# A hybrid layer of attention, RWKV scan and routed experts

A Trainium2 kernel in raw Bass, and a series of changes to it. Each change is traced through the code, then its result is given.

The layer runs as a chain of functions: norm and transpose, projections, memory and neighbourhood attention, the RWKV path, the output projection, routing and experts. The functions take SBUF, PSUM and semaphores from an `ExitStack`, open a `Block`, and give each engine in use its own instruction stream; buffers are reused as the stacks close. `counter` adds 1 to each new semaphore from gpsimd, so waits on these have the form `n + ONE`, and an `nc.all_engine_barrier()` stands between those increments and the printed `Block` openings; `dma_counter` leaves a semaphore at 0. `experts` walks 31 blocks of 128 rows: Pool loads token indices and gathers rows into two slots of `x`, PE transposes and multiplies, and ACT and DVE move the results. Between `out_projection` and the router, Pool clears the semaphores so that the later functions start from 0.

## The inputs

The reference program's inputs, by name, type and shape:

~~~text
x: float32 [1, 1024, 1024]
mem: float32 [1, 256, 1024]
attn_norm_w: float32 [1, 1024]
w_in: float32 [1, 1024, 2944]
na_q_norm_w: float32 [1, 64]
na_k_norm_w: float32 [1, 64]
na_rpb: float32 [1, 8, 15, 31]
rw_mu_prev: float32 [1, 1152]
rw_mu_next: float32 [1, 1152]
rw_w0: float32 [1, 2, 256]
rw_w2: float32 [1, 2, 64, 256]
rw_a0: float32 [1, 2, 256]
rw_a2: float32 [1, 2, 64, 256]
rw_g2: float32 [1, 128, 256]
rw_k_k: float32 [1, 256]
rw_k_a: float32 [1, 256]
rw_r_k: float32 [1, 4, 64]
rw_ln_w: float32 [1, 256]
rw_ln_b: float32 [1, 256]
mem_norm_w: float32 [1, 1024]
w_mem_kv: float32 [1, 1024, 512]
mem_q_norm_w: float32 [1, 64]
mem_k_norm_w: float32 [1, 64]
w_out: float32 [1, 1024, 1024]
ffn_norm_w: float32 [1, 1024]
moe_w_group: float32 [1, 1024, 4]
moe_b_group: float32 [1, 4]
moe_w_expert: float32 [1, 1024, 16]
moe_b_expert: float32 [1, 16]
moe_w_gate: float32 [1, 16, 1024, 512]
moe_w_up: float32 [1, 16, 1024, 512]
moe_w_down: float32 [1, 16, 512, 1024]
~~~

## The kernel

This version passes the check below. Parts that the changes do not touch are left out, as marked.

~~~python
from contextlib import ExitStack
from types import SimpleNamespace
import math
import concourse.bass as bass
from concourse import mybir
F32 = mybir.dt.float32
I32 = mybir.dt.int32
ALU = mybir.AluOpType
ACT = mybir.ActivationFunctionType
AX = mybir.AxisListType
ds = bass.ds
P = 128
D = 1024
KD = D // P
SEQ = 1024
TT = SEQ // P
NMEM = 256
HD = 64
GRID_W = 64
ROWS = SEQ // GRID_W
KH, KW = 8, 16
NA_PAIRS = 4
RW_PAIRS = 2
MEM_PAIRS = 2
C_Q, C_K, C_V, C_RW, C_MQ, C_ALL = 0, 4, 8, 12, 21, 23
RWC = C_MQ - C_RW
CHUNK = 64
NCH = SEQ // CHUNK
NEG = -1.0e30
NG, NE, FF = 4, 16, 512
KF = FF // P
NBLK = 31
RMS_EPS = 1e-6
GN_EPS = 64e-5
DECAY = math.exp(-0.5)
PCOLS = dict(attn_w=8, mem_w=8, naq_w=1, nak_w=1, mq_w=1, mk_w=1, mu_p=9, mu_n=9, w0=4, a0=4,
             k_k=2, k_a=2, r_k=2, ln_w=2, ln_b=2)
PCOL = {}
# ... lines 39 to 42 left out
NPC = _n
CCOLS = dict(ident=128, pair_ones=128, ones=128, before=128, fold=64, eps=1, gn_eps=1,
             l_mask_f=512, l_mask_b=512, x_mask_f=384, x_mask_b=384, iota=32, blk128=8, token=8)
CCOL = {}
# ... lines 47 to 50 left out
NCC = _n
ONE = 1
def counter(nc, stack, name):
    sem = stack.enter_context(nc.semaphore(name))
    nc.gpsimd.sem_inc(sem, ONE)
    return sem
def dma_counter(nc, stack, name):
    return stack.enter_context(nc.semaphore(name))
def window_start(r):
    return min(max(r - KH // 2, 0), ROWS - KH)
def norm_transpose(nc, s, src, tiles, dst, w_col, tag):
    with ExitStack() as c:
        xt = c.enter_context(nc.sbuf_tensor("nt_xt" + tag, [P, 2, D], F32))
        xn = c.enter_context(nc.sbuf_tensor("nt_xn" + tag, [P, 2, D], F32))
        sq = c.enter_context(nc.sbuf_tensor("nt_sq" + tag, [P, 2, D], F32))
        st = c.enter_context(nc.sbuf_tensor("nt_st" + tag, [P, 2, 4], F32))
        ps = c.enter_context(nc.psum_tensor("nt_ps" + tag, [P, 2, KD, P], F32))
# ... lines 68 to 77 left out
        def _(sp):
            with sp.Fori(0, tiles // 2) as i:
                for u in range(2):
                    sp.wait_ge(normed, i * 2 + ONE)
                    sp.dma_start(xt[:, u, :], src[ds(i * 2 + u, 1)].rearrange("a p d -> p (a d)")).then_inc(loaded[u], 16)
        @block.scalar
        def _(act):
            with act.Fori(0, tiles // 2) as i:
                for u in range(2):
                    act.wait_ge(loaded[u], i * 16 + 16 + ONE)
                    act.wait_ge(inv_ready, i * 2 + ONE)
                    act.activation(sq[:, u, :], xt[:, u, :], ACT.Square, accum_out=st[:, u, 0:1]).then_inc(sum_ready, 1)
                for u in range(2):
                    act.wait_ge(sum_ready, i * 2 + u + 1 + ONE)
                    act.activation(st[:, u, 1:2], st[:, u, 0:1], ACT.Sqrt, bias=s.eps, scale=1.0 / D).then_inc(std_ready, 1)
# ... lines 93 to 107 left out
        def _(pe):
            with pe.Fori(0, tiles // 2) as i:
                for u in range(2):
                    pe.wait_ge(normed, i * 2 + u + 1 + ONE)
                    pe.wait_ge(stored, i * 2 + ONE)
                    for k in range(KD):
                        mm = pe.transpose(ps[:, u, k, :], xn[:, u, k * P:(k + 1) * P], s.ident)
                    mm.then_inc(turned, 1)
def memory_kv(nc, s):
    with ExitStack() as c:
        w = c.enter_context(nc.sbuf_tensor("kv_w", [P, KD, 512], F32))
        ps = c.enter_context(nc.psum_tensor("kv_ps", [P, 4, 512], F32))
# ... lines 120 to 124 left out
        def _(sp):
            sp.dma_start(w[:, :, :], s.inp.w_mem_kv.rearrange("(k p) n -> p k n", p=P)).then_inc(loaded, 16)
        @block.tensor
        def _(pe):
            pe.wait_ge(loaded, 16 + ONE)
            for j in range(2):
                for k in range(KD):
                    mm = pe.matmul(ps[:, j, 0:NMEM], w[:, k, j * P:(j + 1) * P], s.memT[:, k, :],
                                   start=(k == 0), stop=(k == KD - 1))
                mm.then_inc(done, 1)
            for m in range(2):
                for k in range(KD):
                    mm = pe.matmul(ps[:, 2 + m, 0:256], s.memT[:, k, m * P:(m + 1) * P], w[:, k, 256:512],
                                   start=(k == 0), stop=(k == KD - 1))
                mm.then_inc(done, 1)
        @block.vector
        def _(dve):
            for j in range(2):
                dve.wait_ge(done, j + 1 + ONE)
                dve.tensor_copy(s.mkT[:, j, :], ps[:, j, 0:NMEM])
        @block.scalar
        def _(act):
            for m in range(2):
                act.wait_ge(done, m + 3 + ONE)
                act.activation(s.mv[:, m, :], ps[:, 2 + m, 0:256], ACT.Copy)
def projection(nc, s):
    with ExitStack() as c:
        w = c.enter_context(nc.sbuf_tensor("pj_w", [P, 2, KD, P], F32))
        ps = c.enter_context(nc.psum_tensor("pj_ps", [P, 2, 2, 512], F32))
# ... lines 154 to 161 left out
        def _(sp):
            def load(i, u):
                sp.wait_ge(done, i * 4 + ONE)
                sp.dma_start(w[:, u, :, :], w_in[:, :, ds((i * 2 + u) * P, P)]).then_inc(loaded[u], 16)
            with sp.Fori(0, C_ALL // 2) as i:
                load(i, 0)
                load(i, 1)
            load(C_ALL // 2, 0)
# ... lines 170 to 185 left out
        def _(act):
            def out(i, u):
                act.wait_ge(done, i * 4 + 2 * u + 1 + ONE)
                act.activation(s.proj[:, ds(i * 2 + u, 1), 0:512], ps[:, u, 0:1, :], ACT.Copy).then_inc(out0, 1)
            with act.Fori(0, C_ALL // 2) as i:
                out(i, 0)
                out(i, 1)
            out(C_ALL // 2, 0)
        @block.vector
        def _(dve):
            def out(i, u):
                dve.wait_ge(done, i * 4 + 2 * u + 2 + ONE)
                dve.tensor_copy(s.proj[:, ds(i * 2 + u, 1), 512:1024], ps[:, u, 1:2, :]).then_inc(out1, 1)
            with dve.Fori(0, C_ALL // 2) as i:
                out(i, 0)
                out(i, 1)
            out(C_ALL // 2, 0)
def bias_table(nc, s):
    rpb = s.inp.na_rpb
    row = 15 * GRID_W
    H = 8
# ... lines 207 to 230 left out
def attention(nc, s, memory):
# ... lines 232 to 235 left out
    G = ROWS
    nv = 0 if memory else ROWS - 1
    vb = -(-nv // 4)
    with ExitStack() as c:
        def sb(name, shape):
            return c.enter_context(nc.sbuf_tensor(f"at{tag}_{name}", shape, F32))
        def sem(name):
            return counter(nc, c, f"at{tag}_{name}")
# ... lines 244 to 258 left out
        ps_s = c.enter_context(nc.psum_tensor(f"at{tag}_ps_s", [P, 2, 512], F32))
        ps_t = c.enter_context(nc.psum_tensor(f"at{tag}_ps_t", [P, 2, 512], F32))
        ps_o = c.enter_context(nc.psum_tensor(f"at{tag}_ps_o", [P, 2, 512], F32))
        ps_n = c.enter_context(nc.psum_tensor(f"at{tag}_ps_n", [P, 2, 512], F32))
# ... lines 263 to 280 left out
        def _(sp):
            if not memory:
                with sp.Fori(0, NA_PAIRS) as j:
                    sp.wait_ge(biased, j * G + ONE)
                    sp.dma_start(tb[:, :], s.bias_dram.rearrange("(j a) c d k -> j (a c) (d k)", a=2)[ds(j, 1)]
                                 .rearrange("o p r -> p (o r)")).then_inc(bias_in, 16)
        @block.scalar
        def _(act):
            def body(j):
                act.activation(sq[:, 0:1, :], q_src(j), ACT.Square).then_inc(sq_ready, 1)
                act.activation(sq[:, 1:2, 0:klen], k_src(j), ACT.Square).then_inc(sq_ready, 1)
                if not memory:
                    act.wait_ge(v_turned, j * vb + ONE)
                    act.activation(vst[:, :].unsqueeze(1), s.proj[:, ds(C_V + j, 1), :], ACT.Copy).then_inc(v_copied, 1)
                for n in range(2):
                    ln = SEQ if n == 0 else klen
                    act.wait_ge(sum_ready, j * 2 + n + 1 + ONE)
                    act.wait_ge(inv_ready, j * 2 + ONE)
                    act.activation(std[:, n, 0:ln], ps_n[:, :, :].rearrange("p a b -> p (a b)")[:, 0:ln], ACT.Sqrt,
                                   bias=s.eps, scale=1.0 / HD).then_inc(std_ready, 1)
                for b in range(vb):
                    m = min(4, nv - 4 * b)
# ... lines 303 to 318 left out
        def _(dve):
            dve.memset(qbd[:, :, :], 0.0).then_inc(zeroed, 1)
            if memory:
                dve.memset(tb[:, :], 0.0).then_inc(zeroed, 1)
            dve.tensor_scalar(qn[:, :], s.par("mq_w" if memory else "naq_w", 1), HD ** -0.5, None, ALU.mult).then_inc(qscaled, 1)
            dve.wait_ge(qscaled, 1 + ONE)
            dve.wait_ge(zeroed, 2 if memory else 1 + ONE)
            def body(j):
                for n in range(2):
# ... lines 328 to 341 left out
                dve.scalar_tensor_tensor(out=kn[:, :].unsqueeze(1), in0=k_src(j), scalar=s.par("mk_w" if memory else "nak_w", 1),
                                         in1=inv[:, 1:2, 0:klen], op0=ALU.mult, op1=ALU.mult).then_inc(qk_ready, 1)
                if not memory:
                    dve.wait_ge(bias_in, j * 16 + 16 + ONE)
                for r in range(G + 3):
                    if r < G:
                        t0 = 0 if memory else (window_start(r) - r + KH - 1) * GRID_W
                        dve.wait_ge(scored, j * G + r + 1 + ONE)
                        dve.wait_ge(exped, j * G + max(r - 1, 0) + ONE)
                        dve.memset(nm[:, r % 2, 1:2], 0.0)
                        dve.tensor_tensor_reduce(ssb[:, r % 2, :], ps_s[:, r % 2, 0:nk], tb[:, t0:t0 + nk], -1.0, 3.0e38,
                                                 ALU.add, ALU.min, nm[:, r % 2, 0:1]).then_inc(biased, 1)
                    if 1 <= r <= G:
                        q = r - 1
                        dve.wait_ge(exped, j * G + q + 1 + ONE)
                        dve.reciprocal(rs[:, q % 2, 1:2], rs[:, q % 2, 0:1]).then_inc(inv_sum, 1)
                        dve.wait_ge(inv_sum, j * G + q + 1 + ONE)
                        dve.wait_ge(turned, j * G + max(q - 1, 0) + ONE)
                        dve.tensor_scalar(pn[:, q % 2, :], pr[:, q % 2, :], rs[:, q % 2, 1:2], None, ALU.mult).then_inc(normed, 1)
                    if r >= 3:
                        q = r - 3
# ... lines 363 to 370 left out
        def _(pe):
            def body(j):
# ... lines 373 to 388 left out
                for r in range(G + 2):
                    ks = 0 if memory else window_start(min(r, G - 1)) * GRID_W
                    if r < G:
                        pe.wait_ge(biased, j * G + max(r - 1, 0) + ONE)
                        pe.matmul(ps_s[:, r % 2, 0:nk], qbd[:, r, :], kn[:, ks:ks + nk], start=True, stop=True).then_inc(scored, 1)
                    if r == 1 and not memory:
                        pe.wait_ge(v_ready, j * vb + vb + ONE)
# ... lines 396 to 412 left out
def shift(nc, s):
    with ExitStack() as c:
        keep = c.enter_context(nc.sbuf_tensor("sh_keep", [P, RWC], F32))
# ... lines 416 to 419 left out
        def _(dve):
            dve.tensor_tensor(keep[:, :], s.par("mu_p", RWC), s.par("mu_n", RWC), ALU.add).then_inc(summed, 1)
            dve.wait_ge(summed, 1 + ONE)
            dve.tensor_scalar(keep[:, :], keep[:, :], -1.0, 1.0, ALU.mult, ALU.add).then_inc(kept, 1)
            for j in range(RWC):
                src, dst = s.proj[:, C_RW + j, :], s.proj[:, j, :]
                dve.wait_ge(scaled, j + 1 + ONE)
                dve.scalar_tensor_tensor(out=dst[:, 1:], in0=src[:, :-1], scalar=s.par("mu_p", RWC)[:, j:j + 1], in1=dst[:, 1:],
                                         op0=ALU.mult, op1=ALU.add).then_inc(mixed, 1)
                dve.wait_ge(mixed, 2 * j + 1 + ONE)
                dve.scalar_tensor_tensor(out=dst[:, :-1], in0=src[:, 1:], scalar=s.par("mu_n", RWC)[:, j:j + 1], in1=dst[:, :-1],
                                         op0=ALU.mult, op1=ALU.add).then_inc(mixed, 1)
        @block.scalar
        def _(act):
            act.wait_ge(kept, 1 + ONE)
            for j in range(RWC):
                act.activation(s.proj[:, j, :], s.proj[:, C_RW + j, :], ACT.Copy, scale=keep[:, j:j + 1]).then_inc(scaled, 1)
S_R, S_K, S_V, S_LW, S_LA, S_LG, S_PROD, S_BONUS = 0, 2, 4, 6, 7, 8, 9, 21
UNITS = [(d, p) for d in range(2) for p in range(RW_PAIRS)]
def prod(s, n):
    return s.proj[:, S_PROD + 4 * n:S_PROD + 4 * n + 4, :] if n < 3 else s.extra[:, 0:4, :]
def gates(nc, s):
    with ExitStack() as c:
        def sem(name):
            return counter(nc, c, "ga_" + name)
        tmp = c.enter_context(nc.sbuf_tensor("ga_tmp", [P, 12, SEQ], F32))
        go = s.mixT[:, 4, :]
        w2, a2, g2 = (s.mixT[:, 5, n * 256:(n + 1) * 256] for n in range(3))
        ps = c.enter_context(nc.psum_tensor("ga_ps", [P, 4, SEQ], F32))
        loaded, kk_scaled, act_in, grouped, taken = (sem(n) for n in ("loaded", "kk_scaled", "act_in", "grouped", "taken"))
        kk_steps, kd_steps, b_ready, go_ready, cum_steps = (sem(n) for n in ("kk_steps", "kd_steps", "b_ready", "go_ready", "cum"))
        exps, scaled_v, scaled_g, bonus_steps = (sem(n) for n in ("exps", "scaled_v", "scaled_g", "bonus"))
        nc.all_engine_barrier()
        block = c.enter_context(nc.Block())
        tanh_lw, sig_lg = s.proj[:, S_LW, :], s.proj[:, S_LG, :]
        def lw(n):
            return tmp[:, n, :]
        def a(n):
            return tmp[:, 4 + n, :]
        def kk(p):
            return tmp[:, 8 + p, :]
        def sq(p):
# ... lines 462 to 465 left out
        def _(sp):
            sp.dma_start(w2[:, :], s.inp.rw_w2.rearrange("d k n -> (d k) n")).then_inc(loaded, 16)
            sp.dma_start(a2[:, :], s.inp.rw_a2.rearrange("d k n -> (d k) n")).then_inc(loaded, 16)
            sp.dma_start(g2[:, :], s.inp.rw_g2).then_inc(loaded, 16)
        @block.tensor
        def _(pe):
# ... lines 472 to 491 left out
        def _(act):
            act.activation(tanh_lw, s.proj[:, S_LW, :], ACT.Tanh).then_inc(act_in, 1)
            act.activation(sig_lg, s.proj[:, S_LG, :], ACT.Sigmoid).then_inc(act_in, 1)
            for p in range(RW_PAIRS):
                act.wait_ge(kk_scaled, p + 1 + ONE)
# ... lines 497 to 503 left out
            for p in range(RW_PAIRS):
                act.wait_ge(grouped, p + 9 + ONE)
                act.activation(s.extra[:, 4 + p, :], ps[:, (8 + p) % 4, :], ACT.Copy).then_inc(taken, 1)
            for p in range(RW_PAIRS):
                act.wait_ge(grouped, p + 11 + ONE)
# ... lines 509 to 520 left out
        def _(dve):
# ... lines 522 to 538 left out
            for p in range(RW_PAIRS):
                dve.wait_ge(taken, 11 + p + ONE)
                dve.tensor_scalar(sq(p), sq(p), 1e-12, None, ALU.max).then_inc(kk_steps, 1)
                dve.wait_ge(kk_steps, 3 * p + 1 + ONE)
                dve.reciprocal(sq(p), sq(p)).then_inc(kk_steps, 1)
# ... lines 544 to 546 left out
            def scale(n):
                d, p = UNITS[n]
                dve.wait_ge(exps, 4 * n + 4 + ONE)
                dve.tensor_tensor(prod(s, n)[:, 0, :], prod(s, n)[:, 0, :], kk(p), ALU.mult).then_inc(scaled_v, 1)
                dve.tensor_tensor(prod(s, n)[:, 1, :], prod(s, n)[:, 1, :], s.proj[:, S_R + p, :], ALU.mult).then_inc(scaled_v, 1)
            dve.wait_ge(kk_steps, 6 + ONE)
            for n, (d, p) in enumerate(UNITS):
# ... lines 554 to 568 left out
        def _(pool):
            pool.wait_ge(kk_steps, 6 + ONE)
            pool.wait_ge(taken, 8 + ONE)
            for n, (d, p) in enumerate(UNITS):
                pool.tensor_tensor(prod(s, n)[:, 2, :], kk(p), a(n), ALU.mult).then_inc(b_ready, 1)
            pool.wait_ge(bonus_steps, 4 + ONE)
            pool.wait_ge(b_ready, 4 + ONE)
            for n in range(4):
                pool.wait_ge(exps, 4 * n + 3 + ONE)
                for j in (2, 3):
                    pool.tensor_tensor(prod(s, n)[:, j, :], prod(s, n)[:, j, :], a(n), ALU.mult).then_inc(scaled_g, 1)
def scan(nc, s):
    NU = len(UNITS)
    with ExitStack() as c:
        def sb(name, shape):
            return c.enter_context(nc.sbuf_tensor("sc_" + name, shape, F32))
        def sem(name):
            return counter(nc, c, "sc_" + name)
        bd = sb("bd", [P, NU, 5, P])
# ... lines 588 to 592 left out
        btv = sb("btv", [P, NU, 320])
        wu = sb("wu", [P, NU, 2, HD])
        st = sb("st", [P, NU, HD])
        ps = c.enter_context(nc.psum_tensor("sc_ps", [P, NU, 2, 512], F32))
        zeroed, packed, unpacked, seeded = (sem(n) for n in ("zeroed", "packed", "unpacked", "seeded"))
        prods, masked, sides = (sem(n) for n in ("products", "masked", "sides"))
        powed, pow_out, improved, inverse = (sem(n) for n in ("powed", "pow_out", "improved", "inverse"))
        crossed, cross_out = sem("crossed"), sem("cross_out")
        w_sum, w_out, u_sum, u_out, y_sum, y_out, s_out = (sem(n) for n in ("w_sum", "w_out", "u_sum", "u_out", "y_sum", "y_out", "s_out"))
        nc.all_engine_barrier()
        block = c.enter_context(nc.Block())
        yb = s.proj[:, 0:4, :].rearrange("p n (c v) -> p n c v", v=HD)
        def chunk_of(i, n):
            return i if UNITS[n][0] == 0 else i * -1 + (NCH - 1)
        @block.gpsimd
        def _(pool):
            pool.memset(bd[:, :, :, :], 0.0).then_inc(zeroed, 1)
            pool.wait_ge(zeroed, 1 + ONE)
            with pool.Fori(0, NCH) as i:
                pool.wait_ge(seeded, i * NU * 2 + ONE)
                for n, (d, p) in enumerate(UNITS):
                    tok = chunk_of(i, n) * CHUNK
                    pool.wait_ge(y_sum, i * NU + ONE)
                    for h in range(2):
                        p0, p1 = h * HD, (h + 1) * HD
                        pool.tensor_copy(bd[p0:p1, n, 0:4, p0:p1], prod(s, n)[p0:p1, :, ds(tok, CHUNK)]).then_inc(packed, 1)
                        pool.tensor_copy(bd[p0:p1, n, 4, p0:p1], s.proj[p0:p1, S_V + p, ds(tok, CHUNK)]).then_inc(packed, 1)
                pool.wait_ge(packed, i * NU * 4 + NU * 4 + ONE)
                for n in range(NU):
# ... lines 622 to 625 left out
        def _(pe):
            with pe.Fori(0, NCH) as i:
                def at(n, per=1):
                    return (i * NU + n) * per
                for n in range(NU):
# ... lines 631 to 639 left out
                    pe.transpose(ps[:, n, 1, 2 * P:3 * P], b[:, 3, :], s.ident)
                    pe.matmul(ps[:, n, 1, 3 * P:3 * P + HD], b[:, 4, :], s.fold, start=True, stop=True).then_inc(prods, 1)
                for n in range(NU):
                    pe.wait_ge(masked, at(n, 2) + 2 + ONE)
                    pe.matmul(ps[:, n, 0, 0:P], lm[:, n, 0:P], xm[:, n, 0:P], start=True, stop=True)
                    pe.matmul(ps[:, n, 0, P:2 * P], xm[:, n, 0:P], lm[:, n, 0:P], start=True, stop=True).then_inc(powed, 1)
                for step in range(3):
                    for n in range(NU):
# ... lines 648 to 660 left out
                for level in range(2):
                    for n in range(NU):
                        pe.wait_ge(improved, (i * NU * 4) + NU * (2 + level) + n + 1 + ONE)
                        pe.matmul(ps[:, n, 0, 0:P], xm[:, n, (level + 1) * P:(level + 2) * P], qq[:, n, 0, :],
                                  start=True, stop=True).then_inc(crossed, 1)
                    for n in range(NU):
                        pe.wait_ge(cross_out, (i * NU * 2) + NU * level + n + 1 + ONE)
# ... lines 668 to 687 left out
        def _(dve):
            dve.memset(st[:, :, :], 0.0).then_inc(s_out, 1)
            with dve.Fori(0, NCH) as i:
# ... lines 691 to 712 left out
                for n in range(NU):
                    ch = chunk_of(i, n)
                    dve.wait_ge(y_sum, at(n) + 1 + ONE)
                    dve.tensor_tensor(st[:, n, :], ps[:, n, 0, 2 * HD:3 * HD],
                                      s.ec[:, n, ds(ch, 1)].to_broadcast([P, HD]), ALU.mult).then_inc(s_out, 1)
                    dve.tensor_copy(yb[:, n, ds(ch, 1), :], ps[:, n, 1:2, 0:HD]).then_inc(y_out, 1)
        @block.scalar
# ... lines 720 to 741 left out
def rwkv_out(nc, s):
    with ExitStack() as c:
        def sem(name):
            return counter(nc, c, "ro_" + name)
        ybd = c.enter_context(nc.sbuf_tensor("ro_ybd", [P, RW_PAIRS, P], F32))
        yt = c.enter_context(nc.sbuf_tensor("ro_yt", [P, RW_PAIRS, SEQ], F32))
        ps = c.enter_context(nc.psum_tensor("ro_ps", [P, RW_PAIRS, 512], F32))
        pn = c.enter_context(nc.psum_tensor("ro_pn", [P, SEQ], F32))
        pb = c.enter_context(nc.psum_tensor("ro_pb", [P, SEQ], F32))
        zeroed, packed, turned, stored = (sem(n) for n in ("zeroed", "packed", "turned", "stored"))
        meaned, centred, squared, spread, rooted, bonus, steps = (sem(n) for n in ("mean", "centred", "sq", "var", "root", "bonus", "steps"))
        nc.all_engine_barrier()
        block = c.enter_context(nc.Block())
        yb = s.proj[:, 0:4, :].rearrange("p n (c v) -> p n c v", v=HD)
        root = s.proj[:, 9:11, :]
        sq = s.proj[:, 11:13, :]
        @block.gpsimd
        def _(pool):
            pool.memset(ybd[:, :, :], 0.0).then_inc(zeroed, 1)
            pool.wait_ge(zeroed, 1 + ONE)
            with pool.Fori(0, NCH) as i:
                for p in range(RW_PAIRS):
                    pool.wait_ge(turned, i * RW_PAIRS + ONE)
                    for h in range(2):
                        p0, p1 = h * HD, (h + 1) * HD
                        pool.tensor_tensor(ybd[p0:p1, p:p + 1, p0:p1], yb[p0:p1, p, ds(i, 1), :], yb[p0:p1, p + 2, ds(i, 1), :],
                                           ALU.add).then_inc(packed, 1)
        @block.tensor
        def _(pe):
            with pe.Fori(0, NCH) as i:
                for p in range(RW_PAIRS):
                    pe.wait_ge(packed, (i * RW_PAIRS + p) * 2 + 2 + ONE)
                    pe.wait_ge(stored, i * RW_PAIRS + ONE)
                    pe.matmul(ps[:, p, 0:HD], ybd[:, p, :], s.fold, start=True, stop=True).then_inc(turned, 1)
            for p in range(RW_PAIRS):
                pe.wait_ge(stored, NCH * RW_PAIRS + ONE)
                if p:
                    pe.wait_ge(rooted, p + ONE)
# ... lines 780 to 792 left out
        def _(act):
            with act.Fori(0, NCH) as i:
                for p in range(RW_PAIRS):
                    act.wait_ge(turned, i * RW_PAIRS + p + 1 + ONE)
                    act.activation(yt[:, p, ds(i * CHUNK, CHUNK)], ps[:, p, 0:HD], ACT.Copy).then_inc(stored, 1)
            for p in range(RW_PAIRS):
                act.wait_ge(centred, p + 1 + ONE)
                act.activation(sq[:, p, :], yt[:, p, :], ACT.Square).then_inc(squared, 1)
                act.wait_ge(spread, p + 1 + ONE)
                act.activation(root[:, p, :], pn[:, :], ACT.Sqrt, bias=s.gn_eps, scale=1.0 / HD).then_inc(rooted, 1)
        @block.vector
        def _(dve):
            for p in range(RW_PAIRS):
                dve.wait_ge(meaned, p + 1 + ONE)
                dve.wait_ge(stored, NCH * RW_PAIRS + ONE)
                dve.scalar_tensor_tensor(out=yt[:, p, :], in0=pn[:, :], scalar=-1.0 / HD, in1=yt[:, p, :], op0=ALU.mult, op1=ALU.add)\
                   .then_inc(centred, 1)
# ... lines 810 to 818 left out
                dve.scalar_tensor_tensor(out=yt[:, p, :], in0=yt[:, p, :], scalar=s.par("ln_b", 2)[:, p:p + 1], in1=v,
                                         op0=ALU.add, op1=ALU.add).then_inc(steps, 1)
                dve.wait_ge(steps, 4 * p + 4 + ONE)
                dve.tensor_tensor(s.mixT[:, 4 + p, :], yt[:, p, :], s.extra[:, 4 + p, :], ALU.mult)
def out_projection(nc, s):
    with ExitStack() as c:
        w = c.enter_context(nc.sbuf_tensor("op_w", [P, KD, D], F32))
        ps = c.enter_context(nc.psum_tensor("op_ps", [P, 4, 512], F32))
        loaded, x_in, done, added = (counter(nc, c, "op_" + n) for n in ("loaded", "x_in", "done", "added"))
        nc.all_engine_barrier()
        block = c.enter_context(nc.Block())
        @block.sync
        def _(sp):
            sp.dma_start(w[:, :, :], s.inp.w_out.rearrange("(k p) n -> p k n", p=P)).then_inc(loaded, 16)
            sp.dma_start(s.x1[:, :, :], s.inp.x.rearrange("(t p) n -> p t n", p=P)).then_inc(x_in, 16)
        @block.tensor
        def _(pe):
            pe.wait_ge(loaded, 16 + ONE)
            with pe.Fori(0, 2) as half:
                for t in range(TT):
                    pe.wait_ge(added, half * TT + max(t - 3, 0) + ONE)
                    for k in range(KD):
                        mm = pe.matmul(ps[:, t % 4, :], s.mixT[:, k, t * P:(t + 1) * P], w[:, k, ds(half * 512, 512)],
                                       start=(k == 0), stop=(k == KD - 1))
                    mm.then_inc(done, 1)
        @block.vector
        def _(dve):
            dve.wait_ge(x_in, 16 + ONE)
            with dve.Fori(0, 2) as half:
                for t in range(TT):
                    dve.wait_ge(done, half * TT + t + 1 + ONE)
                    x = s.x1[:, t, ds(half * 512, 512)]
                    dve.tensor_tensor(x, ps[:, t % 4, :], x, ALU.add).then_inc(added, 1)
def ffn_norm_router(nc, s):
    with ExitStack() as c:
        def sb(name, shape):
            return c.enter_context(nc.sbuf_tensor("fr_" + name, shape, F32))
        def sem(name):
            return counter(nc, c, "fr_" + name)
        sq = sb("sq", [P, D])
        h = sb("h", [P, 2, D])
        hT = sb("hT", [P, 2, KD, P])
        wf = sb("wf", [P, D])
        wr = sb("wr", [P, KD, NG + NE])
        br = sb("br", [P, NG + NE])
        st = sb("st", [P, 2, 4])
        ps = c.enter_context(nc.psum_tensor("fr_ps", [P, 2, KD, P], F32))
        pl = c.enter_context(nc.psum_tensor("fr_pl", [P, 2, 512], F32))
        loaded, sums, roots, invs, normed, turned, copied, logits, biased = (
            sem(n) for n in ("loaded", "sums", "roots", "invs", "normed", "turned", "copied", "logits", "biased"))
        rows_out = [sem("rows_out0"), sem("rows_out1")]
        nc.all_engine_barrier()
        block = c.enter_context(nc.Block())
        h_rows = s.h_dram.rearrange("(t p) n -> t p n", p=P)
        @block.sync
        def _(sp):
            sp.dma_start(wf[:, :], s.inp.ffn_norm_w.to_broadcast([P, D])).then_inc(loaded, 16)
            sp.dma_start(wr[:, :, 0:NG], s.inp.moe_w_group.rearrange("(k p) n -> p k n", p=P)).then_inc(loaded, 16)
            sp.dma_start(wr[:, :, NG:], s.inp.moe_w_expert.rearrange("(k p) n -> p k n", p=P)).then_inc(loaded, 16)
            sp.dma_start(br[:, 0:NG], s.inp.moe_b_group.to_broadcast([P, NG])).then_inc(loaded, 16)
            sp.dma_start(br[:, NG:], s.inp.moe_b_expert.to_broadcast([P, NE])).then_inc(loaded, 16)
            with sp.Fori(0, TT // 2) as i:
                for u in range(2):
                    sp.wait_ge(normed, i * 2 + u + 1 + ONE)
                    sp.dma_start(h_rows[ds(i * 2 + u, 1)].rearrange("o p n -> p (o n)"), h[:, u, :]).then_inc(rows_out[u], 16)
            sp.wait_ge(rows_out[0], 16 * TT // 2 + ONE)
            sp.wait_ge(rows_out[1], 16 * TT // 2 + ONE)
        @block.scalar
        def _(act):
            with act.Fori(0, TT // 2) as i:
                for u in range(2):
                    act.wait_ge(invs, i * 2 + ONE)
                    act.wait_ge(sums, i * 2 + u + ONE)
                    act.activation(sq[:, :].unsqueeze(1), s.x1[:, ds(i * 2 + u, 1), :], ACT.Square, accum_out=st[:, u, 0:1]).then_inc(sums, 1)
                for u in range(2):
                    act.wait_ge(sums, i * 2 + u + 1 + ONE)
                    act.activation(st[:, u, 1:2], st[:, u, 0:1], ACT.Sqrt, bias=s.eps, scale=1.0 / D).then_inc(roots, 1)
                for u in range(2):
                    act.wait_ge(turned, i * 2 + u + 1 + ONE)
                    act.wait_ge(logits, i * 2 + ONE)
                    act.activation(hT[:, u, :, :], ps[:, u, :, :], ACT.Copy).then_inc(copied, 1)
        @block.vector
        def _(dve):
# ... lines 902 to 932 left out
def routing(nc, s):
    with ExitStack() as c:
        def sb(name, shape, dt=F32):
            return c.enter_context(nc.sbuf_tensor("rt_" + name, shape, dt))
        def sem(name):
            return counter(nc, c, "rt_" + name)
# ... lines 939 to 955 left out
        ps = c.enter_context(nc.psum_tensor("rt_ps", [P, 2, 512], F32))
# ... lines 957 to 1026 left out
        def _(act):
            act.wait_ge(step, 7 + ONE)
            act.activation(t4b[:, :, :], t4b[:, :, :], ACT.Exp).then_inc(expd, 1)
            act.wait_ge(step, 24 + ONE)
            act.activation(e2v[:, :], e2v[:, :], ACT.Exp).then_inc(expd, 1)
        @block.tensor
        def _(pe):
            pe.wait_ge(stacked, 1 + ONE)
            flat = both[:, :, :].rearrange("p t e -> p (t e)")
            pe.matmul(ps[:, 0, 0:TT * NE], s.before, flat, start=True, stop=True)
            pe.matmul(ps[:, 1, 0:TT * NE], s.ones, flat, start=True, stop=True).then_inc(ranked, 1)
        @block.sync
        def _(sp):
            sp.wait_ge(zeroed, 1 + ONE)
            sp.dma_start(s.tok_dram.rearrange("(p n) o -> p (n o)", p=P), zeros[:, :]).then_inc(cleared, 16)
            sp.wait_ge(stacked, 2 + ONE)
            sp.dma_start(s.blk_dram, bei[0:1, :]).then_inc(blk_out, 16)
            sp.wait_ge(blk_out, 16 + ONE)
        @block.gpsimd
        def _(pool):
            pool.wait_ge(cleared, 16 + ONE)
            pool.wait_ge(tok_ready, 1 + ONE)
            pool.wait_ge(stacked, 3 + ONE)
            for k in range(2):
                for t in range(TT):
                    pool.indirect_dma_start(out=s.tok_dram, out_offset=bass.IndirectOffsetOnAxis(ap=s.slot[:, k, t:t + 1], axis=0),
                                            in_=toki[:, t:t + 1], in_offset=None).then_inc(scattered, 16)
            pool.wait_ge(scattered, 16 * 2 * TT)
def experts(nc, s):
    with ExitStack() as c:
        def sb(name, shape, dt=F32):
            return c.enter_context(nc.sbuf_tensor("ex_" + name, shape, dt))
        def sem(name):
            return counter(nc, c, "ex_" + name)
        wg = sb("wg", [P, 2, KD, FF])
        wu = sb("wu", [P, 2, KD, FF])
        wd = sb("wd", [P, 2, KF, D])
        idx = sb("idx", [P, 2], I32)
        x = sb("x", [P, 2, D])
        xT = sb("xT", [P, KD, P])
        sg = sb("sg", [P, FF])
        hid = sb("hid", [P, FF])
        hT = sb("hT", [P, KF, P])
        y = sb("y", [P, D])
        spare = sb("spare", [P, 1])
        be = sb("be", [1, 32], I32)
        pt = c.enter_context(nc.psum_tensor("ex_pt", [P, 2, 512], F32))
        ph = c.enter_context(nc.psum_tensor("ex_ph", [P, 512], F32))
        pg = c.enter_context(nc.psum_tensor("ex_pg", [P, 512], F32))
        pu = c.enter_context(nc.psum_tensor("ex_pu", [P, 512], F32))
        py = c.enter_context(nc.psum_tensor("ex_py", [P, 2, 512], F32))
        be_in, spared = sem("be_in"), sem("spared")
        wg_in, wu_in, wd_in = ([sem(n + str(u)) for u in range(2)] for n in ("wg_in", "wu_in", "wd_in"))
        idx_in, x_in = ([dma_counter(nc, c, f"ex_{n}{u}") for u in range(2)] for n in ("idx_in", "x_in"))
        x_turned, x_copied, gated, upped, silu, hidden, h_turned, h_copied, downed, y_half, y_out = (
            sem(n) for n in ("x_turned", "x_copied", "gated", "upped", "silu", "hidden", "h_turned", "h_copied", "downed", "y_half", "y_out"))
        nc.all_engine_barrier()
        block = c.enter_context(nc.Block())
        def blocks(eng, body):
            with eng.Fori(0, NBLK // 2) as i:
                for u in range(2):
                    body(i * 2 + u, i, u)
            body(NBLK - 1, NBLK // 2, 0)
        @block.sync
        def _(sp):
            sp.dma_start(be[:, :], s.blk_dram).then_inc(be_in, 16)
            sp.wait_ge(be_in, 16 + ONE)
            def body(b, i, u):
                e = sp.value_load(be[0:1, ds(b, 1)], min_val=0, max_val=NE - 1)
# ... lines 1096 to 1103 left out
                             .rearrange("o p k f -> p (o k) f")).then_inc(wd_in[u], 16)
            blocks(sp, body)
        @block.gpsimd
        def _(pool):
            tok = s.tok_dram.rearrange("(b p) o -> b p o", p=P)
            def body(b, i, u):
                pool.wait_ge(x_turned, i * 2 + ONE)
                pool.dma_start(idx[:, u:u + 1], tok[ds(b, 1)].rearrange("a p o -> p (a o)")).then_inc(idx_in[u], 16)
                pool.wait_ge(idx_in[u], i * 16 + 16)
                pool.wait_ge(spared, b + ONE)
                pool.tensor_tensor(spare[:, 0:1], s.eps, s.eps, ALU.add).then_inc(spared, 1)
                pool.indirect_dma_start(out=x[:, u, :], out_offset=None, in_=s.h_dram,
                                        in_offset=bass.IndirectOffsetOnAxis(ap=idx[:, u:u + 1], axis=0)).then_inc(x_in[u], 16)
            blocks(pool, body)
        @block.tensor
        def _(pe):
            def body(b, i, u):
                pe.wait_ge(x_in[u], i * 16 + 16)
                pe.wait_ge(x_copied, b + ONE)
                for k in range(KD):
                    mm = pe.transpose(pt[:, k // 4, (k % 4) * P:(k % 4 + 1) * P], x[:, u, k * P:(k + 1) * P], s.ident)
                mm.then_inc(x_turned, 1)
                pe.wait_ge(x_copied, b + 1 + ONE)
                pe.wait_ge(wg_in[u], i * 16 + 16 + ONE)
# ... lines 1128 to 1150 left out
        def _(act):
            y_rows = s.y_dram.rearrange("(b p) n -> b p n", p=P)
            def body(b, i, u):
# ... lines 1154 to 1156 left out
                act.wait_ge(h_turned, b + 1 + ONE)
                act.activation(hT[:, :, :].rearrange("p a b -> p (a b)"), ph[:, :], ACT.Copy).then_inc(h_copied, 1)
                act.wait_ge(downed, b + 1 + ONE)
                act.wait_ge(y_out, b * 16 + ONE)
# ... lines 1161 to 1166 left out
        def _(dve):
            def body(b, i, u):
                dve.wait_ge(x_turned, b + 1 + ONE)
                dve.wait_ge(upped, b + ONE)
                dve.tensor_copy(xT[:, :, :].rearrange("p a b -> p (a b)"), pt[:, :, :].rearrange("p a b -> p (a b)")).then_inc(x_copied, 1)
# ... lines 1172 to 1179 left out
def combine(nc, s, out):
    with ExitStack() as c:
        rows = c.enter_context(nc.sbuf_tensor("cb_rows", [P, 4, 2, D], F32))
# ... lines 1183 to 1188 left out
        def _(pool):
            for t in range(TT):
                if t >= 4:
                    pool.wait_ge(added, 2 * (t - 4) + 2 + ONE)
                for k in range(2):
                    pool.indirect_dma_start(out=rows[:, t % 4, k, :], out_offset=None, in_=s.y_dram,
                                            in_offset=bass.IndirectOffsetOnAxis(ap=s.slot[:, k, t:t + 1], axis=0)).then_inc(come[t % 4][k], 16)
        @block.vector
        def _(dve):
            for t in range(TT):
                for k in range(2):
                    dve.wait_ge(come[t % 4][k], 16 * (t // 4 + 1))
                    if k:
                        dve.wait_ge(added, 2 * t + 1 + ONE)
                    dve.scalar_tensor_tensor(out=s.x1[:, t, :], in0=rows[:, t % 4, k, :], scalar=s.wt[:, k, t:t + 1], in1=s.x1[:, t, :],
                                             op0=ALU.mult, op1=ALU.add).then_inc(added, 1)
        @block.sync
        def _(sp):
            for t in range(TT):
                sp.wait_ge(added, 2 * t + 2 + ONE)
                sp.dma_start(out_rows[t], s.x1[:, t, :]).then_inc(out_done, 16)
            sp.wait_ge(out_done, 16 * TT + ONE)
def hybrid_layer(nc, inp, consts, params, out):
    def dram(name, shape, dt=F32):
        return nc.dram_tensor(name, shape, dt, kind="Internal").ap()
    s = SimpleNamespace(inp=inp)
    s.bias_dram = dram("bias_table", (8, GRID_W, 15, GRID_W))
    s.h_dram = dram("ffn_rows", (SEQ, D))
    s.y_dram = dram("expert_rows", (NBLK * P, D))
    s.tok_dram = dram("slot_tokens", (32 * P, 1), I32)
    s.blk_dram = dram("block_experts", (1, 32), I32)
    top = ExitStack()
    cst = top.enter_context(nc.sbuf_tensor("cst", [P, NCC], F32))
    par = top.enter_context(nc.sbuf_tensor("par", [P, NPC], F32))
    s.par = lambda name, n: par[:, PCOL[name]:PCOL[name] + n]
    for name, w in CCOLS.items():
        vars(s)[name] = cst[:, CCOL[name]:CCOL[name] + w]
    s.l_mask = [s.l_mask_f, s.l_mask_b]
    s.x_mask = [s.x_mask_f, s.x_mask_b]
    with top:
        params_in = top.enter_context(nc.semaphore("params_in"))
        with nc.Block() as block:
            @block.sync
            def _(sp):
                sp.dma_start(cst[:, :], consts).then_inc(params_in, 16)
                sp.dma_start(par[:, :], params).then_inc(params_in, 16)
                sp.wait_ge(params_in, 32)
        s.mixT = top.enter_context(nc.sbuf_tensor("mixT", [P, KD, SEQ], F32))
        with ExitStack() as c_proj:
            s.proj = c_proj.enter_context(nc.sbuf_tensor("proj", [P, C_ALL, SEQ], F32))
            with ExitStack() as c_mem:
                s.mkT = c_mem.enter_context(nc.sbuf_tensor("mkT", [P, 2, NMEM], F32))
                s.mv = c_mem.enter_context(nc.sbuf_tensor("mv", [P, 2, 256], F32))
                with ExitStack() as c:
                    s.memT = c.enter_context(nc.sbuf_tensor("memT", [P, KD, NMEM], F32))
                    norm_transpose(nc, s, inp.mem.rearrange("(t p) n -> t p n", p=P), 2, s.memT, "mem_w", "m")
                    memory_kv(nc, s)
                with ExitStack() as c:
                    s.hT = c.enter_context(nc.sbuf_tensor("hT", [P, KD, SEQ], F32))
                    norm_transpose(nc, s, inp.x.rearrange("(t p) n -> t p n", p=P), TT, s.hT, "attn_w", "x")
                    bias_table(nc, s)
                    projection(nc, s)
                attention(nc, s, memory=True)
                attention(nc, s, memory=False)
            s.extra = c_proj.enter_context(nc.sbuf_tensor("extra", [P, 6, SEQ], F32))
            s.ec = c_proj.enter_context(nc.sbuf_tensor("ec", [P, 4, NCH], F32))
            shift(nc, s)
            gates(nc, s)
            scan(nc, s)
            rwkv_out(nc, s)
        s.x1 = top.enter_context(nc.sbuf_tensor("x1", [P, TT, D], F32))
        out_projection(nc, s)
        with nc.Block() as block:
            @block.gpsimd
            def _(pool):
                pool.sem_clear(range(params_in.num + 1, 256))
        s.logits = top.enter_context(nc.sbuf_tensor("logits", [P, TT, NG + NE], F32))
        s.wt = top.enter_context(nc.sbuf_tensor("wt", [P, 2, TT], F32))
        s.slot = top.enter_context(nc.sbuf_tensor("slot", [P, 2, TT], I32))
        ffn_norm_router(nc, s)
        routing(nc, s)
        experts(nc, s)
        combine(nc, s, out)
def constants(np):
    i, j = np.arange(P)[:, None], np.arange(P)[None, :]
    c = np.zeros((P, NCC), np.float32)
    def put(name, v):
        c[:, CCOL[name]:CCOL[name] + CCOLS[name]] = v
    put("ident", i == j)
    put("pair_ones", i // HD == j // HD)
    put("ones", 1)
# ... lines 1280 to 1294 left out
_INS = ['x', 'mem', 'w_in', 'na_rpb', 'rw_w2', 'rw_a2', 'rw_g2', 'w_mem_kv', 'w_out', 'ffn_norm_w', 'moe_w_group',
        'moe_b_group', 'moe_w_expert', 'moe_b_expert', 'moe_w_gate', 'moe_w_up', 'moe_w_down']
def kernel(**inputs):
# ... lines 1298 to 1311 left out
    def give(name, a):
        a = _np.ascontiguousarray(a)
        arrays[f"in_{name}"] = a
        return nc.dram_tensor(f"in_{name}", a.shape, _mybir.dt.from_np(a.dtype), kind="ExternalInput").ap()
# ... lines 1316 to 1320 left out
    out = nc.dram_tensor("out", (1, SEQ, D), _mybir.dt.float32, kind="ExternalOutput").ap()
# ... lines 1322 to 1325 left out
~~~

## The check

Each version is built for the chip and then run in the instruction-level simulator with its race detector on. The run must end, and the outputs must be finite and agree with the reference within bounds. A version can fail by a data race (a PSUM bank conflict among them), a semaphore race, a deadlock, NaN or inf, wrong values, a read of memory that it has not written, or a refusal by the build. The simulator fills memory that was never written with NaN and refuses most reads of bytes that still belong to an earlier tile.

## Change 1, to the kernel above

~~~diff
--- before.py
+++ after.py
@@ -1075,7 +1075,7 @@
         pg = c.enter_context(nc.psum_tensor("ex_pg", [P, 512], F32))
         pu = c.enter_context(nc.psum_tensor("ex_pu", [P, 512], F32))
         py = c.enter_context(nc.psum_tensor("ex_py", [P, 2, 512], F32))
-        be_in, spared = sem("be_in"), sem("spared")
+        be_in = sem("be_in")
         wg_in, wu_in, wd_in = ([sem(n + str(u)) for u in range(2)] for n in ("wg_in", "wu_in", "wd_in"))
         idx_in, x_in = ([dma_counter(nc, c, f"ex_{n}{u}") for u in range(2)] for n in ("idx_in", "x_in"))
         x_turned, x_copied, gated, upped, silu, hidden, h_turned, h_copied, downed, y_half, y_out = (
@@ -1110,8 +1110,7 @@
                 pool.wait_ge(x_turned, i * 2 + ONE)
                 pool.dma_start(idx[:, u:u + 1], tok[ds(b, 1)].rearrange("a p o -> p (a o)")).then_inc(idx_in[u], 16)
                 pool.wait_ge(idx_in[u], i * 16 + 16)
-                pool.wait_ge(spared, b + ONE)
-                pool.tensor_tensor(spare[:, 0:1], s.eps, s.eps, ALU.add).then_inc(spared, 1)
+                pool.tensor_tensor(spare[:, 0:1], s.eps, s.eps, ALU.add)
                 pool.indirect_dma_start(out=x[:, u, :], out_offset=None, in_=s.h_dram,
                                         in_offset=bass.IndirectOffsetOnAxis(ap=idx[:, u:u + 1], axis=0)).then_inc(x_in[u], 16)
             blocks(pool, body)
@@ -1222,7 +1221,8 @@
     par = top.enter_context(nc.sbuf_tensor("par", [P, NPC], F32))
     s.par = lambda name, n: par[:, PCOL[name]:PCOL[name] + n]
     for name, w in CCOLS.items():
-        vars(s)[name] = cst[:, CCOL[name]:CCOL[name] + w]
+        setattr_ = cst[:, CCOL[name]:CCOL[name] + w]
+        s.__dict__[name] = setattr_
     s.l_mask = [s.l_mask_f, s.l_mask_b]
     s.x_mask = [s.x_mask_f, s.x_mask_b]
     with top:
@@ -1233,31 +1233,32 @@
                 sp.dma_start(cst[:, :], consts).then_inc(params_in, 16)
                 sp.dma_start(par[:, :], params).then_inc(params_in, 16)
                 sp.wait_ge(params_in, 32)
-        s.mixT = top.enter_context(nc.sbuf_tensor("mixT", [P, KD, SEQ], F32))
-        with ExitStack() as c_proj:
-            s.proj = c_proj.enter_context(nc.sbuf_tensor("proj", [P, C_ALL, SEQ], F32))
-            with ExitStack() as c_mem:
-                s.mkT = c_mem.enter_context(nc.sbuf_tensor("mkT", [P, 2, NMEM], F32))
-                s.mv = c_mem.enter_context(nc.sbuf_tensor("mv", [P, 2, 256], F32))
-                with ExitStack() as c:
-                    s.memT = c.enter_context(nc.sbuf_tensor("memT", [P, KD, NMEM], F32))
-                    norm_transpose(nc, s, inp.mem.rearrange("(t p) n -> t p n", p=P), 2, s.memT, "mem_w", "m")
-                    memory_kv(nc, s)
-                with ExitStack() as c:
-                    s.hT = c.enter_context(nc.sbuf_tensor("hT", [P, KD, SEQ], F32))
-                    norm_transpose(nc, s, inp.x.rearrange("(t p) n -> t p n", p=P), TT, s.hT, "attn_w", "x")
-                    bias_table(nc, s)
-                    projection(nc, s)
-                attention(nc, s, memory=True)
-                attention(nc, s, memory=False)
-            s.extra = c_proj.enter_context(nc.sbuf_tensor("extra", [P, 6, SEQ], F32))
-            s.ec = c_proj.enter_context(nc.sbuf_tensor("ec", [P, 4, NCH], F32))
-            shift(nc, s)
-            gates(nc, s)
-            scan(nc, s)
-            rwkv_out(nc, s)
-        s.x1 = top.enter_context(nc.sbuf_tensor("x1", [P, TT, D], F32))
-        out_projection(nc, s)
+        if True:
+            s.mixT = top.enter_context(nc.sbuf_tensor("mixT", [P, KD, SEQ], F32))
+            with ExitStack() as c_proj:
+                s.proj = c_proj.enter_context(nc.sbuf_tensor("proj", [P, C_ALL, SEQ], F32))
+                with ExitStack() as c_mem:
+                    s.mkT = c_mem.enter_context(nc.sbuf_tensor("mkT", [P, 2, NMEM], F32))
+                    s.mv = c_mem.enter_context(nc.sbuf_tensor("mv", [P, 2, 256], F32))
+                    with ExitStack() as c:
+                        s.memT = c.enter_context(nc.sbuf_tensor("memT", [P, KD, NMEM], F32))
+                        norm_transpose(nc, s, inp.mem.rearrange("(t p) n -> t p n", p=P), 2, s.memT, "mem_w", "m")
+                        memory_kv(nc, s)
+                    with ExitStack() as c:
+                        s.hT = c.enter_context(nc.sbuf_tensor("hT", [P, KD, SEQ], F32))
+                        norm_transpose(nc, s, inp.x.rearrange("(t p) n -> t p n", p=P), TT, s.hT, "attn_w", "x")
+                        bias_table(nc, s)
+                        projection(nc, s)
+                    attention(nc, s, memory=True)
+                    attention(nc, s, memory=False)
+                s.extra = c_proj.enter_context(nc.sbuf_tensor("extra", [P, 6, SEQ], F32))
+                s.ec = c_proj.enter_context(nc.sbuf_tensor("ec", [P, 4, NCH], F32))
+                shift(nc, s)
+                gates(nc, s)
+                scan(nc, s)
+                rwkv_out(nc, s)
+            s.x1 = top.enter_context(nc.sbuf_tensor("x1", [P, TT, D], F32))
+            out_projection(nc, s)
         with nc.Block() as block:
             @block.gpsimd
             def _(pool):
~~~

The change removes the `spared` semaphore, leaving the Pool `tensor_tensor` into `spare` with no wait or increment, and rewrites the constant-view assignment and the nesting in `hybrid_layer`. Two things are to be checked: whether successive Pool writes of `spare` across blocks need no semaphore between them, and whether the re-nested code keeps every buffer's allocation order and lifetime.

Every call of Pool's `body` writes the same column through `pool.tensor_tensor(spare[:, 0:1], s.eps, s.eps, ALU.add)`, and after the change that instruction increments nothing. Take blocks 0 and 1, both in trip `i` = 0. Before block 1's write Pool waits for `x_turned` at `i * 2 + ONE` = 1, which the `sem_inc` in `counter` supplies, and for `idx_in[1]` at 16, which the load of `idx[:, 1:2]` supplies. Neither count depends on block 0's `tensor_tensor`.

The Trainium skill's page "GPSIMD Engine Reference" states that a Pool instruction's completion holds back only what waits on its semaphore, not the next Pool instruction. So no semaphore orders the second write of `spare` after the first. Both store `s.eps + s.eps`, so a chip would hold the same bytes; what is broken is the check's race rule.

In `hybrid_layer`, `vars(s)` and `s.__dict__` are one dictionary, and `if True:` only indents the statements under it, so allocations and closes keep their order. The data race on `spare` decides.

Verdict: it fails with a data race.

Result: the version failed with a data race.

~~~text
RaceCondition: Single-core race (core 0)
WRITE(ex_spare) without proper synchronization with prior op WRITE(ex_spare) which is Pool instruction #485, but this WRITE is only synchronized with Pool instructions through #483.
Prior Instruction I-5049 :  PL TensorTensor wait:S[ex_idx_in0]>=R[Pool_tmp_5046] out=[dt.float32@ex_spare_set:[[1, 128], [1, 1]]] in=[dt.float32@cst_set+576:[[2418, 128], [1, 1]], dt.float32@cst_set+576:[[2418, 128], [1, 1]]] op=AluOpType.add 
Current Instruction I-5060 :  PL TensorTensor wait:S[ex_idx_in1]>=R[Pool_tmp_5046] out=[dt.float32@ex_spare_set:[[1, 128], [1, 1]]] in=[dt.float32@cst_set+576:[[2418, 128], [1, 1]], dt.float32@cst_set+576:[[2418, 128], [1, 1]]] op=AluOpType.add 
~~~

## Change 2, to the kernel above

~~~diff
--- before.py
+++ after.py
@@ -1068,14 +1068,13 @@
         hid = sb("hid", [P, FF])
         hT = sb("hT", [P, KF, P])
         y = sb("y", [P, D])
-        spare = sb("spare", [P, 1])
         be = sb("be", [1, 32], I32)
         pt = c.enter_context(nc.psum_tensor("ex_pt", [P, 2, 512], F32))
         ph = c.enter_context(nc.psum_tensor("ex_ph", [P, 512], F32))
         pg = c.enter_context(nc.psum_tensor("ex_pg", [P, 512], F32))
         pu = c.enter_context(nc.psum_tensor("ex_pu", [P, 512], F32))
         py = c.enter_context(nc.psum_tensor("ex_py", [P, 2, 512], F32))
-        be_in, spared = sem("be_in"), sem("spared")
+        be_in = sem("be_in")
         wg_in, wu_in, wd_in = ([sem(n + str(u)) for u in range(2)] for n in ("wg_in", "wu_in", "wd_in"))
         idx_in, x_in = ([dma_counter(nc, c, f"ex_{n}{u}") for u in range(2)] for n in ("idx_in", "x_in"))
         x_turned, x_copied, gated, upped, silu, hidden, h_turned, h_copied, downed, y_half, y_out = (
@@ -1110,8 +1109,7 @@
                 pool.wait_ge(x_turned, i * 2 + ONE)
                 pool.dma_start(idx[:, u:u + 1], tok[ds(b, 1)].rearrange("a p o -> p (a o)")).then_inc(idx_in[u], 16)
                 pool.wait_ge(idx_in[u], i * 16 + 16)
-                pool.wait_ge(spared, b + ONE)
-                pool.tensor_tensor(spare[:, 0:1], s.eps, s.eps, ALU.add).then_inc(spared, 1)
+                pool.wait_ge(x_turned, ONE)
                 pool.indirect_dma_start(out=x[:, u, :], out_offset=None, in_=s.h_dram,
                                         in_offset=bass.IndirectOffsetOnAxis(ap=idx[:, u:u + 1], axis=0)).then_inc(x_in[u], 16)
             blocks(pool, body)
@@ -1208,6 +1206,7 @@
                 sp.wait_ge(added, 2 * t + 2 + ONE)
                 sp.dma_start(out_rows[t], s.x1[:, t, :]).then_inc(out_done, 16)
             sp.wait_ge(out_done, 16 * TT + ONE)
+STOP = None
 def hybrid_layer(nc, inp, consts, params, out):
     def dram(name, shape, dt=F32):
         return nc.dram_tensor(name, shape, dt, kind="Internal").ap()
~~~

The change deletes `spare`, `spared` and the Pool `tensor_tensor` in `experts`, puts `pool.wait_ge(x_turned, ONE)` in their place, and adds a module-level `STOP`. Two things are to be checked: whether no remaining instruction depends on `spare` or `spared`, and whether the `idx_in[u]` and `x_turned` waits alone order the indirect gather after its index load and after the last read of `x[:, u, :]`.

In the kernel above, block 1's write of `spare` waits for `x_turned` at 1, `idx_in[1]` at 16 and `spared` at 2. These are supplied by `sem_inc`, by a DMA, and by Pool's own write for block 0. No other engine's work stands behind them, so a per-block reader of `spare` elsewhere would already race with that write, and the kernel above has no race. Pool's `body` never reads `spare`. In the printed lines `spared` counts that write alone, and the only wait on it stands there to order the next one, so both can go.

`idx_in[u]` starts at 0, and Pool waits for `i * 16 + 16` after each load, so all 16 increments of this load are in before the gather is issued. PE adds one to `x_turned` per block, on the last transpose, and the skill's TensorE page has matmuls finish in program order. `i * 2 + ONE` thus means that blocks 0 to 2i − 1 are transposed. The last reader of `x[:, u, :]` is block 2i + u − 2, inside that range. The added wait asks for 1 from a counter already at 2i + 1 or more.

Verdict: it passes the check.

Result: the version passed the check.

## Change 3, to the kernel above

~~~diff
--- before.py
+++ after.py
@@ -449,7 +449,6 @@
         loaded, kk_scaled, act_in, grouped, taken = (sem(n) for n in ("loaded", "kk_scaled", "act_in", "grouped", "taken"))
         kk_steps, kd_steps, b_ready, go_ready, cum_steps = (sem(n) for n in ("kk_steps", "kd_steps", "b_ready", "go_ready", "cum"))
         exps, scaled_v, scaled_g, bonus_steps = (sem(n) for n in ("exps", "scaled_v", "scaled_g", "bonus"))
-        nc.all_engine_barrier()
         block = c.enter_context(nc.Block())
         tanh_lw, sig_lg = s.proj[:, S_LW, :], s.proj[:, S_LG, :]
         def lw(n):
@@ -599,7 +598,6 @@
         powed, pow_out, improved, inverse = (sem(n) for n in ("powed", "pow_out", "improved", "inverse"))
         crossed, cross_out = sem("crossed"), sem("cross_out")
         w_sum, w_out, u_sum, u_out, y_sum, y_out, s_out = (sem(n) for n in ("w_sum", "w_out", "u_sum", "u_out", "y_sum", "y_out", "s_out"))
-        nc.all_engine_barrier()
         block = c.enter_context(nc.Block())
         yb = s.proj[:, 0:4, :].rearrange("p n (c v) -> p n c v", v=HD)
         def chunk_of(i, n):
@@ -750,7 +748,6 @@
         pb = c.enter_context(nc.psum_tensor("ro_pb", [P, SEQ], F32))
         zeroed, packed, turned, stored = (sem(n) for n in ("zeroed", "packed", "turned", "stored"))
         meaned, centred, squared, spread, rooted, bonus, steps = (sem(n) for n in ("mean", "centred", "sq", "var", "root", "bonus", "steps"))
-        nc.all_engine_barrier()
         block = c.enter_context(nc.Block())
         yb = s.proj[:, 0:4, :].rearrange("p n (c v) -> p n c v", v=HD)
         root = s.proj[:, 9:11, :]
~~~

The change removes the `nc.all_engine_barrier()` call that stands before the `Block` in `gates`, `scan` and `rwkv_out`. Two things are to be checked: whether each engine's first accesses in these functions stay ordered after the previous function's use of the same SBUF and PSUM, and whether the counters' initial `sem_inc` on gpsimd stays ordered with other engines' increments and waits.

`shift` closes its `Block` before `gates` opens another. What such a close provides shows after `out_projection`: DVE raises `added` to 17, PE's largest wait on it is 8 + 4 + 1 = 13, and Pool then runs `pool.sem_clear(...)` with no barrier call between. The passing kernel relies on the closed `Block` to put those last increments first. The same close puts `shift`'s writes of `s.proj` ahead of ACT's read of `s.proj[:, S_LW, :]`.

The increments by `counter` come after that close. `gates` issues fourteen `nc.gpsimd.sem_inc(sem, ONE)`, and the deleted barrier stood behind them. ACT's body now begins at once, with `Tanh` and `Sigmoid`, each `.then_inc(act_in, 1)`, and no wait before either.

In the form `n + ONE`, the value 2 of `act_in` announces `Tanh`. Pool and `Tanh` reach it, or, with Pool late, `Tanh` and `Sigmoid` do. A wait at 2 has two possible sets of increments behind it, which is a semaphore race. `Tanh` is in both sets, so at this wait a chip's data would be unharmed; the check's rule is broken.

Verdict: it fails with a semaphore race.

Result: the version failed with a semaphore race.

~~~text
SemaphoreRace: PE (I-2900) waits for semaphore $172 ga_act_in >= 2, which can be met by Activation (I-2937) (incremented it to 1), Pool (I-2878) (incremented it to 2) and also by Activation (I-2937) (incremented it to 1), Pool (I-2878) (incremented it to 2), Activation (I-2938) (incremented it to 3), Activation (I-2940) (incremented it to 4), Activation (I-2942) (incremented it to 5): on hardware the wait may pass after either.
~~~
